# Attention value product: lookahead of the transpose-and-split stage in `weighted`, and the buffers behind it

A Trainium2 kernel in Tile, reviewed for correctness before it was run.

## The reference

~~~python
import math
import jax, jax.numpy as jnp
from jax import lax
import numpy as np
D_MODEL = 1024
BATCH = 1
SEQ = 1024
DEPTH = 1
CHUNK = 64
QBLK = 128
EPS = 1e-6
NEG = -1e30
SSM_WIDTH = D_MODEL
SSM_GROUP = 16
SSM_GROUPS = SSM_WIDTH // SSM_GROUP
SSM_STATE = 64
DT_MIN = 1e-3
DT_MAX = 1e-1
N_HEADS = 8
HEAD_DIM = 128
N_KV_HEADS = 2
Q_PER_KV = N_HEADS // N_KV_HEADS
ATT_WIDTH = N_HEADS * HEAD_DIM
KV_WIDTH = N_KV_HEADS * HEAD_DIM
IDX_HEADS = 16
IDX_DIM = 64
TOPK_MAX = 256
ROPE_THETA = 500000.0
ATT_ROT = HEAD_DIM // 4
IDX_ROT = IDX_DIM // 4
FFN_HIDDEN = -(-8 * D_MODEL // (3 * 256)) * 256
SPLIT_SIZES = (SSM_WIDTH, ATT_WIDTH, KV_WIDTH, KV_WIDTH, IDX_HEADS * IDX_DIM, IDX_DIM, IDX_HEADS, D_MODEL, D_MODEL)
IN_WIDTH = SSM_WIDTH + ATT_WIDTH + 2 * KV_WIDTH + IDX_HEADS * IDX_DIM + IDX_DIM + IDX_HEADS + 2 * D_MODEL
kernel_name = 'hybrid_s5_dsa_gated_block'
def _split_points():
    pts, acc = [], 0
    for s in SPLIT_SIZES[:-1]:
        acc += s
        pts.append(acc)
    return pts
def _rmsnorm(x, g):
    xf = x.astype(jnp.float32)
    y = xf * lax.rsqrt(jnp.mean(xf * xf, axis=-1, keepdims=True) + EPS)
    return (y * g.astype(jnp.float32)).astype(x.dtype)
def _rope_partial(x, pos, rot_dim):
    half = rot_dim // 2
    inv_freq = ROPE_THETA ** (-jnp.arange(half, dtype=jnp.float32) / half)
    ang = pos.astype(jnp.float32)[:, None] * inv_freq[None, :]
    cos = jnp.cos(ang)[:, None, :]
    sin = jnp.sin(ang)[:, None, :]
    xr = x[..., :rot_dim].astype(jnp.float32)
    x1, x2 = xr[..., :half], xr[..., half:]
    rot = jnp.concatenate([x1 * cos - x2 * sin, x1 * sin + x2 * cos], axis=-1).astype(x.dtype)
    return jnp.concatenate([rot, x[..., rot_dim:]], axis=-1)
def _s5_branch(u, a_re, a_im, log_dt, b_re, b_im, c_re, c_im, d_skip, w_glu):
    bsz, L, _ = u.shape
    f32 = jnp.float32
    uf = u.astype(f32).reshape(bsz, L, SSM_GROUPS, SSM_GROUP)
    dt = jnp.exp(log_dt.astype(f32))[:, None]
    ar = a_re.astype(f32)
    ai = a_im.astype(f32)
    mag = jnp.exp(ar * dt)
    lb_re = mag * jnp.cos(ai * dt)
    lb_im = mag * jnp.sin(ai * dt)
    num_re = lb_re - 1.0
    num_im = lb_im
    den = ar * ar + ai * ai
    f_re = (num_re * ar + num_im * ai) / den
    f_im = (num_im * ar - num_re * ai) / den
    bu_re = jnp.einsum('blgc,gpc->lbgp', uf, b_re.astype(f32))
    bu_im = jnp.einsum('blgc,gpc->lbgp', uf, b_im.astype(f32))
    x_re = f_re * bu_re - f_im * bu_im
    x_im = f_re * bu_im + f_im * bu_re
    shp = (L, 1, SSM_GROUPS, SSM_STATE)
    a_s_re = jnp.broadcast_to(lb_re, shp)
    a_s_im = jnp.broadcast_to(lb_im, shp)
    def combine(e1, e2):
        a1r, a1i, b1r, b1i = e1
        a2r, a2i, b2r, b2i = e2
        return (a2r * a1r - a2i * a1i,
                a2r * a1i + a2i * a1r,
                a2r * b1r - a2i * b1i + b2r,
                a2r * b1i + a2i * b1r + b2i)
    _, _, h_re, h_im = lax.associative_scan(combine, (a_s_re, a_s_im, x_re, x_im), axis=0)
    y = (jnp.einsum('lbgp,gcp->blgc', h_re, c_re.astype(f32))
         - jnp.einsum('lbgp,gcp->blgc', h_im, c_im.astype(f32))
         + d_skip.astype(f32) * uf)
    y = jax.nn.gelu(y.reshape(bsz, L, SSM_WIDTH))
    y = y * jax.nn.sigmoid(y @ w_glu.astype(f32))
    return y.astype(u.dtype)
def _dsa_branch(q, k, v, qi, ki, wi, pos):
    bsz, L, _ = q.shape
    f32 = jnp.float32
    k_sel = min(TOPK_MAX, L // 4)
    nblk = L // QBLK
    q = _rope_partial(q.reshape(bsz, L, N_HEADS, HEAD_DIM), pos, ATT_ROT)
    k = _rope_partial(k.reshape(bsz, L, N_KV_HEADS, HEAD_DIM), pos, ATT_ROT)
    v = v.reshape(bsz, L, N_KV_HEADS, HEAD_DIM)
    qi = _rope_partial(qi.reshape(bsz, L, IDX_HEADS, IDX_DIM), pos, IDX_ROT)
    ki = _rope_partial(ki.reshape(bsz, L, 1, IDX_DIM), pos, IDX_ROT)[:, :, 0].astype(f32)
    key_chunk = pos // CHUNK
    def to_blocks(a):
        return jnp.moveaxis(a.reshape((bsz, nblk, QBLK) + a.shape[2:]), 1, 0)
    def block_fn(args):
        qb, qib, wb, qpos = args
        rel = jnp.einsum('bqhd,bsd->bqhs', qib.astype(f32), ki) * (IDX_DIM ** -0.5)
        score = jnp.einsum('bqhs,bqh->bqs', jax.nn.relu(rel), wb.astype(f32) * (IDX_HEADS ** -0.5))
        allowed = key_chunk[None, :] <= (qpos // CHUNK)[:, None]
        score = jnp.where(allowed[None], score, NEG)
        top_val, top_idx = lax.top_k(score, k_sel)
        valid = top_val > 0.5 * NEG
        kg = jax.vmap(lambda kk, ii: kk[ii])(k, top_idx)
        vg = jax.vmap(lambda vv, ii: vv[ii])(v, top_idx)
        qg = qb.reshape(bsz, QBLK, N_KV_HEADS, Q_PER_KV, HEAD_DIM)
        s = jnp.einsum('bqgrd,bqkgd->bqgrk', qg, kg).astype(f32) * (HEAD_DIM ** -0.5)
        s = jnp.where(valid[:, :, None, None, :], s, NEG)
        p = jax.nn.softmax(s, axis=-1).astype(v.dtype)
        o = jnp.einsum('bqgrk,bqkgd->bqgrd', p, vg)
        return o.reshape(bsz, QBLK, ATT_WIDTH)
    out = lax.map(block_fn, (to_blocks(q), to_blocks(qi), to_blocks(wi), pos.reshape(nblk, QBLK)))
    return jnp.moveaxis(out, 0, 1).reshape(bsz, L, ATT_WIDTH)
def setup_inputs(seed: int = 0) -> dict:
    key = jax.random.key(seed)
    ks = jax.random.split(key, 19)
    f32 = jnp.float32
    G, P, C = SSM_GROUPS, SSM_STATE, SSM_GROUP
    def nrm(k, shape, scale):
        return jax.random.normal(k, shape, f32) * scale
    x = nrm(ks[0], (BATCH, SEQ, D_MODEL), 1.0)
    norm1_g = 1.0 + nrm(ks[1], (DEPTH, D_MODEL), 0.02)
    w_in = nrm(ks[2], (DEPTH, D_MODEL, IN_WIDTH), D_MODEL ** -0.5)
    a_re = -0.5 * jnp.exp(nrm(ks[3], (DEPTH, G, P), 0.02))
    a_im = math.pi * jnp.arange(P, dtype=f32) + nrm(ks[4], (DEPTH, G, P), 0.02)
    log_dt = jax.random.uniform(ks[5], (DEPTH, G), f32, math.log(DT_MIN), math.log(DT_MAX))
    b_re = nrm(ks[6], (DEPTH, G, P, C), (2 * C) ** -0.5)
    b_im = nrm(ks[7], (DEPTH, G, P, C), (2 * C) ** -0.5)
    c_re = nrm(ks[8], (DEPTH, G, C, P), P ** -0.5)
    c_im = nrm(ks[9], (DEPTH, G, C, P), P ** -0.5)
    d_skip = nrm(ks[10], (DEPTH, G, C), 1.0)
    w_glu = nrm(ks[11], (DEPTH, SSM_WIDTH, SSM_WIDTH), SSM_WIDTH ** -0.5)
    w_branch_a = nrm(ks[12], (DEPTH, SSM_WIDTH, D_MODEL), SSM_WIDTH ** -0.5)
    w_branch_b = nrm(ks[13], (DEPTH, ATT_WIDTH, D_MODEL), ATT_WIDTH ** -0.5)
    w_out = nrm(ks[14], (DEPTH, D_MODEL, D_MODEL), D_MODEL ** -0.5)
    norm2_g = 1.0 + nrm(ks[15], (DEPTH, D_MODEL), 0.02)
    w_ffn_in = nrm(ks[16], (DEPTH, D_MODEL, 2 * FFN_HIDDEN), D_MODEL ** -0.5)
    w_ffn_out = nrm(ks[17], (DEPTH, FFN_HIDDEN, D_MODEL), FFN_HIDDEN ** -0.5)
    norm_f_g = 1.0 + nrm(ks[18], (D_MODEL,), 0.02)
    return {'x': x, 'norm1_g': norm1_g, 'w_in': w_in, 'a_re': a_re, 'a_im': a_im, 'log_dt': log_dt,
            'b_re': b_re, 'b_im': b_im, 'c_re': c_re, 'c_im': c_im, 'd_skip': d_skip, 'w_glu': w_glu,
            'w_branch_a': w_branch_a, 'w_branch_b': w_branch_b, 'w_out': w_out, 'norm2_g': norm2_g,
            'w_ffn_in': w_ffn_in, 'w_ffn_out': w_ffn_out, 'norm_f_g': norm_f_g}
def reference(x, norm1_g, w_in, a_re, a_im, log_dt, b_re, b_im, c_re, c_im, d_skip, w_glu,
              w_branch_a, w_branch_b, w_out, norm2_g, w_ffn_in, w_ffn_out, norm_f_g):
    L = x.shape[1]
    pos = jnp.arange(L, dtype=jnp.int32)
    split_pts = _split_points()
    for i in range(DEPTH):
        h = _rmsnorm(x, norm1_g[i])
        proj = h @ w_in[i]
        u, q, k, v, qi, ki, wi, ga, gb = jnp.split(proj, split_pts, axis=-1)
        ya = _s5_branch(u, a_re[i], a_im[i], log_dt[i], b_re[i], b_im[i], c_re[i], c_im[i], d_skip[i], w_glu[i])
        yb = _dsa_branch(q, k, v, qi, ki, wi, pos)
        merged = jax.nn.sigmoid(ga) * (ya @ w_branch_a[i]) + jax.nn.sigmoid(gb) * (yb @ w_branch_b[i])
        x = x + merged @ w_out[i]
        h2 = _rmsnorm(x, norm2_g[i])
        g, up = jnp.split(h2 @ w_ffn_in[i], [FFN_HIDDEN], axis=-1)
        x = x + (jax.nn.silu(g) * up) @ w_ffn_out[i]
    return _rmsnorm(x, norm_f_g)
_drawn_inputs = setup_inputs
def setup_inputs(seed=0):
    import zlib
    import numpy as np
    out = dict(_drawn_inputs(seed))
    spreads = {}
    factors = {'norm1_g': 5.656,
     'a_re': 8.0,
     'a_im': 2.877,
     'log_dt': 2.972,
     'b_re': 4.045,
     'b_im': 4.095,
     'c_re': 4.086,
     'c_im': 4.062,
     'norm2_g': 3.934,
     'norm_f_g': 2.908}
    for name, (base, spread) in spreads.items():
        noise = np.random.default_rng([zlib.crc32(name.encode()), seed]).standard_normal(out[name].shape)
        drawn = base * np.exp(spread * noise) if base else spread * noise
        out[name] = __import__('jax').numpy.asarray(drawn.astype(out[name].dtype))
    for name, factor in factors.items():
        out[name] = (out[name] * factor).astype(out[name].dtype)
    return out
~~~

## The kernel before

This version passed the check below.

Parts that the change does not touch are left out, as marked.

~~~python
import math
from contextlib import ExitStack
import concourse.bass as bass
import concourse.tile as tile
from concourse import mybir
from concourse._compat import with_exitstack
F32 = mybir.dt.float32
F32R = mybir.dt.float32r
I32 = mybir.dt.int32
BF16 = mybir.dt.bfloat16
AF = mybir.ActivationFunctionType
OP = mybir.AluOpType
AX = mybir.AxisListType
PSUM = bass.MemoryType.PSUM
P = 128
D = 1024
L = 1024
KT = 8
EPS = 1e-6
NEG = -1e30
TOPK = 256
NA = 4
QSCALE = 1.0 / math.sqrt(128.0)
TINY = 2.0 ** -126
LIM = -4.9999996974480125e+29
FFN = 2816
FT = FFN // P
T_KI, T_V, T_U, T_Q, T_QI, T_GA, T_GB, T_GLU, T_BRA, T_BRB, T_OUT, T_FFN = (
# ... lines 29 to 32 left out
SSV = 5
GPW = 4
YJ = 28
S5R = (2, 3, 3)
RAWT = None
LATE = (3, 2, 1, 0)
FP = (6, 7)
IDXR = (2, 3, 2, 2)
# ... lines 41 to 43 left out
PGB = 4
BRB1 = 4
@with_exitstack
def block_kernel(ctx, tc, xT, gv, wk, wfo, rope, s5s, s5b, s5c, ldt, dsk, cst, cm, out):
    nc = tc.nc
    V, S, G, PE, SP = nc.vector, nc.scalar, nc.gpsimd, nc.tensor, nc.sync
    const = ctx.enter_context(tc.tile_pool(name="const", bufs=1))
    dram = ctx.enter_context(tc.tile_pool(name="dram", bufs=1, space=bass.MemoryType.DRAM))
    wp = ctx.enter_context(tc.tile_pool(name="wp", bufs=2))
    pg = ctx.enter_context(tc.tile_pool(name="pg", bufs=PGB, space=PSUM))
    px = ctx.enter_context(tc.tile_pool(name="px", bufs=8 - PGB, space=PSUM))
    gvt = const.tile([P, 3, KT], F32, name="gvt")
    S.dma_start(out=gvt, in_=gv)
    ones = const.tile([P, 1], F32, name="ones")
    V.memset(ones, 1.0)
    warm = const.tile([P, 1], F32, name="warm")
    S.activation(warm, ones, AF.Copy)
    ident = const.tile([P, P], F32, name="ident")
# ... lines 62 to 67 left out
    def load_w(t, kt=KT, src=None, eng=None):
        raw = wp.tile([P, KT, P], F32, tag="raw", name="raw")
# ... lines 70 to 72 left out
        hi = pool.tile([P, KT, P], F32R, tag="whi", name="whi")
        lo = pool.tile([P, KT, P], F32R, tag="wlo", name="wlo")
# ... lines 75 to 77 left out
    POOLW = G.tensor_copy
    def rstd_bcast(pool, ss, dst, cols, keep=None, pool2=None):
        n = (cols.stop - cols.start) // P
        pp, tag = pool2 or (px, "x")
        sm = pp.tile([P, 512], F32, tag=tag, name="ssm")
# ... lines 83 to 85 left out
        v = pool.tile([P, 8], F32, tag="rs_v", name="rs_v")
        r = pool.tile([P, 8], F32, tag="rs_r", name="rs_r")
        t = pool.tile([P, 8], F32, tag="rs_t", name="rs_t")
# ... lines 89 to 99 left out
        for j0 in range(0, n, 4):
            w = min(4, n - j0)
            bc = pp.tile([P, 512], F32, tag=tag, name="bc")
            for j in range(w):
# ... lines 104 to 107 left out
    ALL = slice(0, L)
    HALVES = [H0, H1]
    off = [0]
    for i in range(2, 8):
        off.append(off[-1] + P * (i + 1))
    mp = tc.alloc_tile_pool(name="mp", bufs=1)
    sc = mp.tile([P, off[-1]], F32, name="sc")
    seg = lambda i: sc[:, off[i - 2]:off[i - 1]]
    rqi = mp.tile([P, KT], F32, name="rqi")
    rq = mp.tile([P, KT], F32, name="rq")
    nrq = mp.tile([P, KT], F32, name="nrq")
    cmz = mp.tile([P, 256], F32, name="cmz")
    V.memset(cmz[:, :P], 0.0)
    S.dma_start(out=cmz[:, P:], in_=cm)
    hp = tc.alloc_tile_pool(name="hp", bufs=1)
    h_hi = hp.tile([P, KT, L], F32R, name="h_hi")
    h_lo = hp.tile([P, KT, L], F32R, name="h_lo")
    rb = hp.tile([P, L], F32, name="rb")
    def head(first_w):
        with tc.tile_pool(name="xp", bufs=1, side="right") as xp:
            ss = [xp.tile([P, L], F32, name=f"ss{j}") for j in range(2)]
            ws = []
            for k in range(KT):
                x = (xp.tile([P, L], F32, tag="x", name="x", bufs=4) if k < 4 else
                     ep.tile([P, L], F32, tag=("eh", "el")[k % 2], name="x"))
                SP.dma_start(out=x, in_=xT[k * P:(k + 1) * P])
                if k < len(first_w):
                    ws.append(load_w(first_w[k]))
                g = gvt[:, 0, k:k + 1]
                S.activation(h_hi[:, k], x, AF.Copy, scale=g)
# ... lines 138 to 149 left out
    kscr = dram.tile([2, 2, P, L], F32R, name="kscr")
    vscr = dram.tile([2, KT, P, 256], F32R, name="vscr")
    qscr = dram.tile([KT, P, 8, 2, P], F32R, name="qscr")
    qiscr = dram.tile([2, 64, 16, 768], F32R, name="qiscr")
    gscr = dram.tile([2, KT, P, L], F32, name="gscr")
    mascr = dram.tile([KT, P, L], F32, name="mascr")
    oscr = dram.tile([2, P, 8, 512], F32R, name="oscr")
    mscr = dram.tile([KT, P, 512], F32, name="mscr")
    x2scr = dram.tile([KT, P, L], F32, name="x2scr")
    hscr = dram.tile([FT, P, L], F32, name="hscr")
    uscr = [dram.tile([8, P, P], F32, name=f"uscr{b}") for b in range(8)]
    yscr = [dram.tile([P, 8, P], F32, name=f"yscr{b}") for b in range(8)]
    ep = tc.alloc_tile_pool(name="ep", bufs=2, side="right")
    tk = tc.alloc_tile_pool(name="tk", bufs=1, side="right")
    ip = tc.alloc_tile_pool(name="ip", bufs=1, side="right")
    ki1 = ip.tile([P, L], F32R, name="ki1")
    ki2 = ip.tile([P, L], F32R, name="ki2")
    wq = ip.tile([P, 6, 16], F32, name="wq")
# ... lines 168 to 170 left out
    def split_rb(hi, lo, ps, c):
        t = ep.tile([P, 512], F32, tag="et", name="et")[:, :c.stop - c.start]
# ... lines 173 to 176 left out
    def gemm(ws, act, evac, chunks=HALVES, pool=None):
        hi, lo = ws
        for c in chunks:
            n = c.stop - c.start
            full = px.tile([P, 512], F32, tag="x", name="gx") if pool else pg.tile([P, 512], F32, tag="g", name="g")
# ... lines 182 to 187 left out
    H = (h_hi, h_lo)
    def hilo(width=L):
        hi = ep.tile([P, L], F32R, tag="eh", name="eh")
        lo = ep.tile([P, L], F32R, tag="el", name="el")
        return hi[:, :width], lo[:, :width]
    def table(tag, k, c):
        t = rp.tile([P, 512], F32, tag=tag, name=tag)[:, :c.stop - c.start]
        S.dma_start(out=t, in_=rope[k, :, c])
        return t
    def job_ki(ws):
        ra = rp.tile([P, L], F32, tag="t3", name="ra")
        def evac(c, ps):
# ... lines 200 to 202 left out
            xs = rp.tile([P, 512], F32, tag="t4", name="xs")
# ... lines 204 to 218 left out
    def job_kn(j, ws, pool=None):
        hi, lo = hilo()
        pw = px.tile([P, 512], F32, tag="x", name="pw") if j == 0 else None
# ... lines 222 to 236 left out
    def rope2(x1, x2, c, s):
        n = x1.shape[1]
        t1 = rp.tile([P, 512], F32, tag="t4", name="t1")[:, :n]
        t2 = rp.tile([P, 512], F32, tag="t5", name="t2")[:, :n]
# ... lines 241 to 246 left out
    QC = [slice(256, 640), slice(640, 1024)]
    def heads_job(base, b1, b2, tab, chunks, w, t0, put):
        def jobs(b):
            xt = rp.tile([P, L], F32, tag=("t2" if b == b1 else "t3"), name="xt")[:, :w]
# ... lines 251 to 275 left out
    def job_u(b):
        o = ep.tile([P, L], F32, tag="eh", name="uo")
# ... lines 278 to 282 left out
    def job_gate(w, m):
        o = ep.tile([P, L], F32, tag="eh", name="go")
# ... lines 285 to 287 left out
    def job_v(d):
        o = ep.tile([P, L], F32, tag="eh", name="vo")
        gemm(load_w(T_V + d), H, lambda c, ps: V.tensor_tensor(o[:, c], ps, rb[:, c], op=OP.mult))
        hi, lo = hilo()
        for c in range(2):
            pv = px.tile([P, 512], F32, tag="x", name="pv")
# ... lines 294 to 304 left out
    def job_idx(h):
        st = ip.tile([P, 768], F32R, tag="st", name="st", bufs=2)
        dm(SP, st, qiscr[:, :, h].rearrange("a d t -> (a d) t"))
        for i in range(2, 8):
            for c in pieces(i):
                n = c.stop - c.start
                ps = px.tile([P, 512], F32, tag="x", name="ips")[:, :n]
# ... lines 312 to 320 left out
    scp = tc.alloc_tile_pool(name="scp", bufs=1, side="right")
    GR = 64
    wr = scp.tile([P, GR, 9], F32, name="wr")
    wi = scp.tile([P, GR, 9], F32, name="wi")
    wfr = scp.tile([P, GR, 8], F32, name="wfr")
    wfs = scp.tile([P, GR, 8], F32, name="wfs")
    r8 = scp.tile([P, GR], F32, name="r8")
    qh = scp.tile([P, GR // 2], F32, name="qh")
    ql = scp.tile([P, GR // 2], F32, name="ql")
    cvec = scp.tile([P, P], F32, name="cvec")
    hpi = scp.tile([P, 1], F32, name="hpi")
    dk = scp.tile([16, GR], F32, name="dk")
    toep = [scp.tile([P, 4, P], F32, name=f"toep{j}") for j in range(2)]
    MAGIC = 12582912.0
    TWO_PI_S = 6.2831850
    def s5_consts():
        tp = sct
        n_t = [0]
        def T():
            n_t[0] += 1
            return tp.tile([P, GR], F32, name=f"c{n_t[0]}")
# ... lines 342 to 344 left out
        MU, AD, SU = OP.mult, OP.add, OP.subtract
        ai2 = tp.tile([P, 2, GR], F32, name="ai2")
# ... lines 347 to 358 left out
        def expm1_parts(x):
            n, r, q, e = T(), T(), T(), T()
            ei = tp.tile([P, GR], I32, name=f"ei{n_t[0]}")
            rnd(n, x, 1.4426950408889634)
            ts(n, n, -126.0, 127.0, OP.max, OP.min)
            stt(r, n, -0.693145751953125, x, MU, AD)
            stt(r, n, -1.42860682030941723e-6, r, MU, AD)
# ... lines 366 to 370 left out
            return q, ei.bitcast(F32)
        dt, x, th = T(), T(), T()
        q, p2 = expm1_parts(ld)
        stt(dt, q, 1.0, p2, AD, MU)
        tt(x, ar, dt, MU)
        tt(th, ai, dt, MU)
        q, p2 = expm1_parts(x)
        mag, em1 = T(), T()
# ... lines 379 to 381 left out
        n, r = T(), T()
        rnd(n, th, 1.0 / (2 * math.pi))
        stt(r, n, -6.28125, th, MU, AD)
        stt(r, n, -C2A, r, MU, AD)
        stt(r, n, -C2B, r, MU, AD)
        rc, s1, s2 = T(), T(), T()
        ts(rc, r, 3.1415925, -3.1415925, OP.min, OP.max)
        S.activation(s1, rc, AF.Sin)
        S.activation(s2, rc, AF.Sin, scale=0.5)
# ... lines 391 to 413 left out
        u1 = tp.tile([P, GR, 4], F32, name="u1")
        u2 = tp.tile([P, GR, 4], F32, name="u2")
# ... lines 416 to 438 left out
        rh = tp.tile([P, GR], F32R, name="rh")
# ... lines 440 to 455 left out
    def s5_angles(b, sp):
        MU, AD, SU = OP.mult, OP.add, OP.subtract
        gt = G.tensor_tensor
        W = [P, 4, P]
        t1, t2 = [sp.tile(W, F32, tag=t, name=t) for t in ("t1", "t2")]
        t3 = sp.tile([P, 4, 9, 16], F32, tag="m2", name="t3").rearrange("p g s c -> p (g s c)")[:, :512]
# ... lines 462 to 468 left out
        gt(t1, t1, t2, op=AD)
        V.tensor_scalar(t1, t1, 0.5, -0.5, op0=OP.min, op1=OP.max)
        S.activation(t2, t1, AF.Abs)
        return t1, t2
    def s5_half(b, hf, sp, U, ang):
        g0 = b * 8 + hf * 4
        gs = slice(g0, g0 + 4)
        MU, AD, SU = OP.mult, OP.add, OP.subtract
        gt = G.tensor_tensor
        W = [P, 4, P]
        def T(tag, bufs=1):
            return sp.tile(W, F32, tag=tag, name=tag, bufs=bufs)
        bco = lambda t, e0, n: t[:, gs, e0:e0 + n, None].to_broadcast([P, 4, n, 16])
        bb = sp.tile([P, 2, 4, 16], F32, tag="bb", name="bb")
        cc = sp.tile([P, 2, 4, 16], F32, tag="cc", name="cc")
# ... lines 484 to 487 left out
        m2 = sp.tile([P, 4, 9, 16], F32, tag="m2", name="m2")
        bt = sp.tile([P, 4, 8, 16], F32, tag="bt", name="bt")
# ... lines 490 to 492 left out
        ct1 = sp.tile([P, 4, 9, 16], F32, tag="ct1", name="ct1", bufs=2)
# ... lines 494 to 497 left out
        pt = px.tile(W, F32, tag="x", name="s5t")
# ... lines 499 to 501 left out
        pk = px.tile(W, F32, tag="x", name="s5k")
        for g in range(4):
            PE.matmul(pk[:16, g], bt[:, g, 7], ct1[:, g, 0:8], start=True, stop=True)
        kt = sp.tile([16, 4, P], F32, tag="kt", name="kt")
        dd = sp.tile([16, 4, 16], F32, tag="dd", name="dd")
# ... lines 507 to 520 left out
        pa = px.tile(W, F32, tag="x", name="s5a")
# ... lines 522 to 536 left out
        py = px.tile(W, F32, tag="x", name="s5y")
# ... lines 538 to 540 left out
        ys = sp.tile(W, F32, tag="ys", name="ys")
# ... lines 542 to 544 left out
    def s5_batch(b, sp):
        U = sp.tile([P, 8, P], F32, tag="U", name="U", bufs=1)
# ... lines 547 to 551 left out
    def topk():
        bits = tk.tile([P, 6], I32, name="bits")
        cand = tk.tile([P, 6], I32, name="cand")
        cnt = tk.tile([P, 6], F32, name="cnt")
        thr = tk.tile([P, 6], F32, name="thr")
        msk = tk.tile([P, 6], I32, name="msk")
        lim = tk.tile([P, 6], F32, name="lim")
        junk = tk.tile([P, L], BF16, name="junk")
        junk2 = tk.tile([P, L], BF16, name="junk2")
        zero = tk.tile([P, 1], F32, name="zero")
# ... lines 562 to 565 left out
            n = P * (j + 3)
            V.tensor_scalar(junk[:, :n], seg(j + 2), t[:, j:j + 1], None, op0=op, op1=OP.add,
                            accum_out=cnt[:, j:j + 1])
        V.memset(thr, 0.0)
        for j in range(6):
            count_v(thr, j)
        V.tensor_scalar(bits, cnt, TOPK - 0.5, -1.0, op0=OP.is_lt, op1=OP.mult)
        yield
        for k in range(30, -1, -1):
            V.tensor_scalar(cand, bits, 1 << k, None, op0=OP.bitwise_xor)
            for j in range(6):
                n = P * (j + 3)
                if j < NA:
                    S.activation(junk2[:, :n], seg(j + 2), AF.Sign, bias=cand.bitcast(F32)[:, j:j + 1], scale=-1.0,
                                 accum_out=cnt[:, j:j + 1])
                else:
                    count_v(cand.bitcast(F32), j, OP.is_lt)
            V.tensor_tensor(msk, cnt, lim, op=OP.is_le)
            V.copy_predicated(bits, msk, cand)
            yield
        t = bits.bitcast(F32)
        V.tensor_scalar(cand, bits, 0x7FFFFFFF, None, op0=OP.bitwise_and)
        V.tensor_scalar(thr, cand.bitcast(F32), 1.25 * 2.0 ** -24, None, op0=OP.mult)
        V.tensor_tensor(thr, thr, t, op=OP.add)
        for j in range(NA):
            count_v(thr, j)
        V.memset(cnt[:, NA:], 0.0)
        V.tensor_scalar(cnt, cnt, TOPK - 0.5, None, op0=OP.is_ge)
        V.tensor_tensor(thr, thr, t, op=OP.subtract)
        V.tensor_tensor(thr, thr, cnt, op=OP.mult)
        V.tensor_tensor(thr, thr, t, op=OP.add)
        V.tensor_scalar(cand, thr.bitcast(I32), 0x7FFFFFFF, None, op0=OP.bitwise_and)
        V.tensor_scalar(cnt, cand.bitcast(F32), TINY, None, op0=OP.is_ge)
        V.tensor_tensor(thr, thr, cnt, op=OP.mult)
        yield
        V.tensor_scalar(thr, thr, LIM, None, op0=OP.max)
        for i in range(7, 1, -1):
            n = P * (i + 1)
            x, t = seg(i), thr[:, i - 2:i - 1]
            eq = ep.tile([P, L], F32, tag="eh", name="eq")
            pre = ep.tile([P, L], F32, tag="el", name="pre")
            V.tensor_scalar(eq[:, :n], x, t, None, op0=OP.is_equal)
            V.tensor_tensor_scan(pre[:, :n], eq[:, :n], zero.to_broadcast([P, n]), 0.0, op0=OP.add, op1=OP.add)
            V.tensor_scalar(x, x, t, None, op0=OP.is_gt, op1=OP.add, accum_out=cnt[:, i - 2:i - 1])
            V.tensor_scalar(cnt[:, i - 2:i - 1], cnt[:, i - 2:i - 1], -1.0, float(TOPK), op0=OP.mult, op1=OP.add)
            V.scalar_tensor_tensor(eq[:, :n], pre[:, :n], cnt[:, i - 2:i - 1], eq[:, :n],
                                   op0=OP.is_le, op1=OP.mult)
            V.scalar_tensor_tensor(x, x, -1.0, eq[:, :n], op0=OP.add, op1=OP.add)
            V.tensor_scalar(x, x, -NEG, None, op0=OP.mult)
            yield
    def job_glu(m, ya):
        def evac(c, ps):
            sg = ep.tile([P, 512], F32, tag="et", name="sg")
            t = ep.tile([P, 512], F32, tag="et", name="yt")
            S.activation(sg, ps, AF.Sigmoid)
            V.tensor_tensor(t, r32(y_hi[:, m, c]), r32(y_lo[:, m, c]), op=OP.add)
            V.tensor_tensor(t, t, sg, op=OP.mult)
            split(ya[0][:, m, c], ya[1][:, m, c], t)
        gemm(load_w(T_GLU + m, eng=POOLW), (y_hi, y_lo), evac)
    def gate_in(w, m, c):
        t = ep.tile([P, L], F32, tag="eh", name="gate")[:, :c.stop - c.start]
        SP.dma_start(out=t, in_=gscr[w, m, :, c])
        S.activation(t, t, AF.Sigmoid)
        return t
    def ksteps(ws, act, c, ps):
        hi, lo = ws
        for k in range(KT):
            PE.matmul(ps, hi[:, k], act[0][:, k, c], start=(k == 0), stop=False)
            PE.matmul(ps, hi[:, k], act[1][:, k, c], start=False, stop=False)
            PE.matmul(ps, lo[:, k], act[0][:, k, c], start=False, stop=(k == KT - 1))
            yield
    def branch_a(ya):
        nxt = load_w(T_BRA, eng=POOLW)
        for m in range(8):
            ws, gt_ = nxt, gate_in(0, m, ALL)
            for c in HALVES:
                ps = pg.tile([P, 512], F32, tag="g", name="g")
                yield from ksteps(ws, ya, c, ps)
                V.tensor_tensor(gt_[:, c], ps, gt_[:, c], op=OP.mult)
                if m < 7 and c is H0:
                    nxt = load_w(T_BRA + m + 1, eng=POOLW)
            SP.dma_start(out=mascr[m], in_=gt_)
    def branch_b(ob, c, put):
        nxt = load_w(T_BRB)
        for m in range(8):
            ws, gt_ = nxt, gate_in(1, m, c)
            ma = ep.tile([P, L], F32, tag="el", name="ma")[:, :512]
            SP.dma_start(out=ma, in_=mascr[m, :, c])
            if m < 7:
                nxt = load_w(T_BRB + m + 1)
            ps = pg.tile([P, 512], F32, tag="g", name="g")
            yield from ksteps(ws, ob, c, ps)
            V.tensor_tensor(gt_, ps, gt_, op=OP.mult)
            V.tensor_tensor(gt_, gt_, ma, op=OP.add)
            put(m, gt_)
    def scores(i, g, kk, at, pr):
        nk = P * (i + 1)
        q = at.tile([P, 4, 2, P], F32R, tag="q", name="q", bufs=2)
        dm(SP, q, qscr[i, :, 4 * g:4 * g + 4])
        mask = cmz[:, P * (1 - i):] if i < 2 else seg(i)
        mx = at.tile([P, 4, 4], F32, tag="mx", name="mx", bufs=2)
        for h in range(4):
            p = at.tile([P, L], F32, tag="p", name="p", bufs=8)
            pc = pieces(i)
            for n, c in enumerate(pc):
                ps = px.tile([P, 512], F32, tag="x", name="sps")[:, :c.stop - c.start]
                PE.matmul(ps, q[:, h, 0], kk[g][0][:, c], start=True, stop=False)
                PE.matmul(ps, q[:, h, 0], kk[g][1][:, c], start=False, stop=False)
                PE.matmul(ps, q[:, h, 1], kk[g][0][:, c], start=False, stop=True)
                V.tensor_tensor_reduce(p[:, c], ps, mask[:, c], scale=1.0,
                                       scalar=(-3e38 if n == 0 else mx[:, h, n - 1:n]),
                                       op0=OP.add, op1=OP.max, accum_out=mx[:, h, n:n + 1])
            n = len(pc)
            V.tensor_scalar(mx[:, h, 2:3], mx[:, h, n - 1:n], nrq[:, i:i + 1], None, op0=OP.mult)
            S.activation(p[:, :nk], p[:, :nk], AF.Exp, bias=mx[:, h, 2:3], scale=rq[:, i:i + 1],
                         accum_out=mx[:, h, 3:4])
            V.reciprocal(mx[:, h, 3:4], mx[:, h, 3:4])
            if h % 2 or i < 4:
                V.tensor_scalar(p[:, :nk], p[:, :nk], mx[:, h, 3:4], None, op0=OP.mult)
            else:
                S.activation(p[:, :nk], p[:, :nk], AF.Copy, scale=mx[:, h, 3:4])
            pr.append(p)
            yield
    def weighted(i, g, vv, at, pr, ob):
        def flip(kb):
            pt = pg.tile([P, 512], F32, tag="g", name="pt")
            for h in range(4):
                PE.transpose(pt[:, h * P:(h + 1) * P], pr[h][:, kb * P:(kb + 1) * P], ident)
            th = at.tile([P, 512], F32R, tag="th", name="th", bufs=2)
            tl = at.tile([P, 512], F32R, tag="tl", name="tl", bufs=2)
            split(th, tl, pt)
            return th, tl
        t = flip(0)
        po = pg.tile([P, 512], F32, tag="g", name="po")
        for kb in range(i + 1):
            nt = flip(kb + 1) if kb < i else None
            th, tl = t
            PE.matmul(po, vv[g][0][:, kb], th, start=(kb == 0), stop=False)
            PE.matmul(po, vv[g][1][:, kb], th, start=False, stop=False)
            PE.matmul(po, vv[g][0][:, kb], tl, start=False, stop=(kb == i))
            t = nt
            yield
        ov = po.rearrange("p (h t) -> p h t", h=4)
        if ob is None:
            sb = ep.tile([P, L], F32R, tag="el", name="sb")
            sh, sl = sb[:, :512], sb[:, 512:]
            split(sh, sl, po)
            for part, t in ((0, sh), (1, sl)):
                dm(SP, oscr[part, :, 4 * g:4 * g + 4, (i - 4) * P:(i - 3) * P],
                   t.rearrange("p (h t) -> p h t", h=4))
        else:
            split(ob[0][:, 4 * g:4 * g + 4, i * P:(i + 1) * P], ob[1][:, 4 * g:4 * g + 4, i * P:(i + 1) * P], ov)
    def attention(units, kk, vv, at, ob):
        prs = [[] for _ in units]
        yield from scores(*units[0], kk, at, prs[0])
        for n, (i, g) in enumerate(units):
            nx = scores(*units[n + 1], kk, at, prs[n + 1]) if n + 1 < len(units) else iter(())
            done = 0
            for kb, _ in enumerate(weighted(i, g, vv, at, prs[n], ob)):
                while done < 4 * (kb + 1) / (i + 1):
                    next(nx, None)
                    done += 1
                yield
    def job_out(m, c, mg, xg, ss):
        xt = ep.tile([P, L], F32, tag="eh", name="xt")[:, :512]
        SP.dma_start(out=xt, in_=xT[m * P:(m + 1) * P, c])
        ps = pg.tile([P, 512], F32, tag="g", name="g")
        drain(ksteps(load_w(T_OUT + m), mg, slice(0, 512), ps))
        t = ep.tile([P, 512], F32, tag="et", name="nt")
        V.tensor_tensor(t, ps, xt, op=OP.add)
        SP.dma_start(out=x2scr[m, :, c], in_=t)
        add_sq(t, ss[:, c], m == 0)
        S.activation(xg[:, m, c], t, AF.Copy, scale=gvt[:, 1, m:m + 1])
    def add_sq(x, ss, first, eng=None):
        if first:
            S.activation(ss, x, AF.Square)
        else:
            sq = ep.tile([P, L], F32, tag="el", name="sq")[:, :x.shape[1]]
            S.activation(sq, x, AF.Square)
            (eng or V).tensor_tensor(ss, ss, sq, op=OP.add)
    def hl(t, k, n=1):
        return t[:, k] if n == 1 else t[:, k:k + n].rearrange("p a b -> p (a b)")
    def ffn_pair(j, B, ft, sm, first, hook=None):
        ra, rw = [wp.tile([P, KT, P], F32, tag="raw", name="raw") if first or t == RAWT else
                  ft.tile([P, KT, P], F32, tag=t, name=t, bufs=2) for t in ("ra", "rw")]
        SP.dma_start(out=ra, in_=wk[T_FFN + j])
        SP.dma_start(out=rw, in_=wk[T_FFN + FT + j])
        a11, a12, a21, a22 = ra[:, :4], ra[:, 4:], rw[:, :4], rw[:, 4:]
        s1, s2, s3, s4 = [sm.tile([P, 4, P], F32, tag=f"s{q}", name=f"s{q}") for q in range(1, 5)]
        G.tensor_tensor(s1, a21, a22, op=OP.add)
        G.tensor_tensor(s2, s1, a11, op=OP.subtract)
        G.tensor_tensor(s3, a11, a21, op=OP.subtract)
        G.tensor_tensor(s4, a12, s2, op=OP.subtract)
        state = {"n": 0}
        def mul(a, b):
            n = state["n"]
            if n % 2 == 0:
                state["w"] = (wp.tile([P, KT, P], F32R, tag="whi", name="whi"),
                              wp.tile([P, KT, P], F32R, tag="wlo", name="wlo"))
            state["n"] += 1
            hi, lo = [t[:, 4 * (n % 2):4 * (n % 2) + 4] for t in state["w"]]
            split(hi, lo, a)
            ps = (px, pg)[n % 2].tile([P, 512], F32, tag="xg"[n % 2], name="pm")
            for k in range(4):
                PE.matmul(ps, hi[:, k], b[:, k], start=(k == 0), stop=False)
                PE.matmul(ps, hi[:, k], b[:, 4 + k], start=False, stop=False)
                PE.matmul(ps, lo[:, k], b[:, k], start=False, stop=(k == 3))
            return ps
        def T(tag):
            return ft.tile([P, 512], F32, tag=tag, name=tag, bufs=2)
        def add(o, a, b):
            V.tensor_tensor(o, a, b, op=OP.add)
            return o
        gate = ep.tile([P, L], F32, tag="eh", name="gate")
        hid = ep.tile([P, L], F32, tag="el", name="hid")
        m1 = T("m1")
        S.copy(m1, mul(a11, B["b11"]))
        u2 = add(T("u2"), mul(s2, B["t2"]), m1)
        u3 = add(T("u3"), mul(s3, B["t3"]), u2)
        m5 = mul(s1, B["t1"])
        u4 = add(T("u4"), m5, u2)
        add(hid[:, H1], m5, u3)
        add(gate[:, H1], mul(s4, B["b22"]), u4)
        if hook:
            hook()
        add(gate[:, H0], mul(a12, B["b21"]), m1)
        add(hid[:, H0], mul(a22, B["t4"]), u3)
        for c in (H1, H0):
            G.tensor_tensor(gate[:, c], gate[:, c], rb2[:, c], op=OP.mult)
            S.activation(gate[:, c], gate[:, c], AF.Silu)
            G.tensor_tensor(gate[:, c], gate[:, c], rb2[:, c], op=OP.mult)
            V.tensor_tensor(hid[:, c], hid[:, c], gate[:, c], op=OP.mult)
        SP.dma_start(out=hscr[j], in_=hid)
    def drain(it):
        for _ in it:
            pass
    w0, w1 = head([T_KI, T_KI + 1])
    sct = tc.alloc_tile_pool(name="sct", bufs=1, side="right")
    rp = tc.alloc_tile_pool(name="rp", bufs=1, side="right")
    job_ki(w0)
    job_kn(0, w1)
    job_kn(1, load_w(T_KI + 2), px)
    job_u(0)
    qi = heads_job(T_QI, 0, 4, 4, QC, 768, 256, put_qi)
    qq = heads_job(T_Q, 0, 1, 2, HALVES, L, 0, put_q)
    for j in qi[:2] + qq[:2]:
        j()
    rp.release()
    s5_consts()
    sct.release()
    wx.append(tc.alloc_tile_pool(name="wx", bufs=1, side="right"))
    sp = tc.alloc_tile_pool(name="sp", bufs=1, side="right")
    U_ = [lambda b=b: job_u(b) for b in range(8)]
    q_ = qq[2:]
    main = qi[2:6] + U_[1:2] + qi[6:] + U_[2:3] + q_[:2] + U_[3:4] + q_[2:4] + U_[4:5] + q_[4:]
    gates = [lambda w=w, m=m: job_gate(w, m) for w in range(2) for m in range(8)]
    vs = [lambda d=d: job_v(d) for d in range(2)]
    main += U_[5:6] + vs[:1] + gates[:2] + U_[6:7] + vs[1:] + gates[2:4] + U_[7:] + gates[4:]
    def chain(*gs):
        for g in gs:
            yield from g
    s5 = chain(*[s5_batch(b, sp) for b in range(8)])
    idx = chain(*[job_idx(h) for h in range(16)])
    tkg = topk()
# ... lines 830 to 832 left out
    def gelu_in():
        for b in range(8):
            yl = ep.tile([P, 8, P], F32, tag="eh", name="yl")
            yg = ep.tile([P, P, 8], F32, tag="el", name="yg")
# ... lines 837 to 841 left out
    for j, f in enumerate(main):
# ... lines 843 to 850 left out
        if j == YJ:
            drain(s5)
            drain(idx)
            sp.release()
            wx.pop().release()
            scp.release()
            ip.release()
            yp = tc.alloc_tile_pool(name="yp", bufs=1, side="right")
            y_hi = yp.tile([P, KT, L], F32R, name="y_hi")
            y_lo = yp.tile([P, KT, L], F32R, name="y_lo")
# ... lines 861 to 865 left out
    yap = tc.alloc_tile_pool(name="yap", bufs=1)
    ya = (yap.tile([P, KT, L], F32R, name="ya_hi"), yap.tile([P, KT, L], F32R, name="ya_lo"))
# ... lines 868 to 874 left out
    at = tc.alloc_tile_pool(name="at", bufs=1, side="right")
    for t_ in ("th", "tl"):
        at.tile([P, 512], F32R, tag=t_, name=t_, bufs=2)
    kk = [[at.tile([P, L], F32R, name=f"kk{g}{part}") for part in range(2)] for g in range(2)]
    vv = [[at.tile([P, KT, P], F32R, name=f"vv{g}{part}") for part in range(2)] for g in range(2)]
    bra = branch_a(ya)
    for _ in range(BRA0):
        next(bra, None)
    early = attention([(i, g) for i in (7, 6, 5, 4) for g in range(2)], kk, vv, at, None)
    def load_kv(g, t, scr):
        for part in range(2):
# ... lines 886 to 896 left out
    op_ = tc.alloc_tile_pool(name="op", bufs=1)
    ob = (op_.tile([P, 8, L], F32R, name="o_hi"), op_.tile([P, 8, L], F32R, name="o_lo"))
# ... lines 899 to 901 left out
    brb = branch_b(ob, H1, lambda m, t: SP.dma_start(out=mscr[m], in_=t))
    for n, _ in enumerate(attention([(i, g) for i in LATE for g in range(2)], kk, vv, at, ob)):
        if n >= BRB0:
            for _ in range(BRB1):
                next(brb, None)
    drain(brb)
    at.release()
    mbp = tc.alloc_tile_pool(name="mbp", bufs=1, side="right")
    map_ = tc.alloc_tile_pool(name="map", bufs=1, side="right")
    def slot(key):
        return pools[key[:-1]].tile([P, KT, 512], F32R, tag="q" + key[-1], name=key)
    pools = {"mb": mbp, "ma": map_}
    mgB = (slot("mb0"), slot("mb1"))
    for m in range(8):
        t = ep.tile([P, 512], F32, tag="et", name="mt")
# ... lines 917 to 922 left out
    xp2 = tc.alloc_tile_pool(name="xp2", bufs=1)
    ss = xp2.tile([P, L], F32, name="ss2")
    rb2 = xp2.tile([P, L], F32, name="rb2")
    cbp = pools["c"] = tc.alloc_tile_pool(name="cbp", bufs=1)
    sm = tc.alloc_tile_pool(name="sm", bufs=1)
    xgp = tc.alloc_tile_pool(name="xgp", bufs=1)
    xg = xgp.tile([P, KT, L], F32, name="xg")
    B = {"b22": slot("c0"), "t3": slot("c1"), "t2": slot("c2")}
    def put(key, k, x):
        split(B[key][:, k], B[key][:, 4 + k], x)
    for m in range(8):
        job_out(m, H1, mgB, xg, ss)
        if m >= 4:
# ... lines 936 to 938 left out
            put("t3", k, xg[:, k, H0])
    rstd_bcast(ep, ss, rb2, H1)
    B["b11"], B["t1"] = slot("mb0"), slot("mb1")
    for k in range(4):
# ... lines 943 to 957 left out
    ft = tc.alloc_tile_pool(name="ft", bufs=1)
    for j in range(FT):
        ffn_pair(j, B, ft, sm, j == 0, None if j else lambda: rstd_bcast(ep, ss, rb2, H0))
    KP, HM = 5, (slice(0, 512), slice(512, 1024))
    K1, K2, KT0 = 0, 2 * KP, 4 * KP
    RS = [r32(slot(key)) for key in ("mb0", "c2", "c1", "mb1", "c0")]
    map_.release()
    mq = tc.alloc_tile_pool(name="mq", bufs=1, side="right")
    ss0 = mq.tile([P, KT, 512], F32, tag="s0", name="s0")
    ss1, raw3 = [mq.tile([P, 2, 512], F32, tag=t, name=t) for t in ("s1", "raw3")]
    bh3, bl3 = [mq.tile([P, 2, 512], F32R, name=t) for t in ("bh3", "bl3")]
# ... lines 969 to 974 left out
    def paced(ins, queue):
        q = queues[queue]
        if q:
            tc.add_manual_dep(ins.ins, q[-1].ins.name,
                              mybir.DependencyInfo(mybir.DependencyClass.NoSync, mybir.DependencyReason.DATA),
                              reason="paced")
        q.append(ins)
    def load(out, in_):
        paced(SP.dma_start(out=out, in_=in_), "load")
# ... lines 984 to 990 left out
    def raw_w(k0, kp, mh):
        t = (raw3 if n_raw[0] % 3 == 2 else
             two(wp.tile([P, KT, P], F32, tag="raw", name="raw")))
# ... lines 994 to 996 left out
    def rings():
# ... lines 998 to 1000 left out
        a = [two(pool.tile([P, KT, P], F32R, tag=t, name=t)) for t in ("whi", "wlo")]
        if n < 2:
            b = [two(ft.tile([P, KT, P], F32R, tag=t, name=t, bufs=2)) for t in ("ra", "rw")]
        elif n % 3 == 1:
            b = [bh3, bl3]
        else:
            b = [ep.tile([P, L], F32R, tag=t, name=t).rearrange("p (a b) -> p a b", a=2) for t in ("eh", "el")]
# ... lines 1008 to 1010 left out
    AD, SU = OP.add, OP.subtract
# ... lines 1012 to 1040 left out
    def bank(x):
        return [(px if x else pg).tile([P, 512], F32, tag="gx"[x], name="pm") for _ in range(4)]
# ... lines 1043 to 1053 left out
    ORDER = (2, 1, 5, 6, 3, 7, 4)
    steps = [(p, kp) for p in ORDER for kp in range(KP)]
    ready, wz, x2 = [], [], []
    def ahead(n):
        while len(ready) < min(n, len(steps)):
            ready.append(prep(*steps[len(ready)]))
    def fetch(n):
        if n < KP:
# ... lines 1062 to 1083 left out
    def tail_in(q):
        if q == 0:
            tact.append(slot("c0"))
            twt.append(mq.tile([P, KT, 512], F32R, tag="s0", name="tw"))
        raw = (wp.tile([P, KT, P], F32, tag="raw", name="raw") if q % 2 else
               mq.tile([P, 2, 512], F32, tag="s1", name="traw")).rearrange("p a b -> p (a b)")
# ... lines 1090 to 1093 left out
    def fout(c, m):
        ps = pg.tile([P, 512], F32, tag="g", name="g")[:, :c.stop - c.start]
# ... lines 1096 to 1102 left out
        acc(m, c, ps)
    nt = []
    def finish(c):
        if not nt or c is HB[0]:
            nt.append(r32(slot(("mb1", "mb0")[len(nt)])))
        o = nt[0] if c is H1 else nt[1][:, :, c]
        for k in range(KT):
            g = gvt[:, 2, k:k + 1]
# ... lines 1111 to 1118 left out
    HB = (slice(0, 256), slice(256, 512))
# ... lines 1120 to 1129 left out
    xr = tc.alloc_tile_pool(name="xr", bufs=1)
    x2 += [xr.tile([P, L], F32, name=f"x2_{m}") for m in range(8)]
    wz.append(tc.alloc_tile_pool(name="wz", bufs=1))
    for t_ in ("whi", "wlo"):
        wz[0].tile([P, KT, P], F32R, tag=t_, name=t_)
    X1 = bank(1)
    Y = None
    pend = []
    for n, (p, kp) in enumerate(steps):
        if kp == 0:
            if p in (2, 5):
                Y = bank(0)
# ... lines 1142 to 1151 left out
        if pend:
            pend.pop(0)()
        if 24 <= n < 28:
            tail_in(n - 24)
        if p == 4 and kp == 1:
            rstd_bcast(ep, ss, rb2, H1, pool2=(pg, "g"))
            finish(H1)
        if kp == KP - 1:
# ... lines 1160 to 1164 left out
    tail(HB[0])
    rstd_bcast(ep, ss, rb2, HB[0])
    tail(HB[1], lambda: finish(HB[0]))
    rstd_bcast(ep, ss, rb2, HB[1])
    finish(HB[1])
    wz[0].release()
# ... lines 1171 to 1174 left out
    xp2.release()
    ep.release()
_COLS = {"u": 0, "q": 1024, "k": 2048, "v": 2304, "qi": 2560, "ki": 3584, "wi": 3648, "ga": 3664, "gb": 4688}
def lay_out(inputs):
# ... lines 1179 to 1182 left out
    C = _COLS
# ... lines 1184 to 1198 left out
    big = np.concatenate(mats, axis=1)
    nt = big.shape[1] // 128
    wk = np.ascontiguousarray(big.reshape(8, 128, nt, 128).transpose(2, 1, 0, 3))
    wfo = np.ascontiguousarray(a["w_ffn_out"][0].reshape(22, 128, 1024))
    xT = np.ascontiguousarray(a["x"][0].T)
# ... lines 1204 to 1233 left out
def kernel(**inputs):
# ... lines 1235 to 1239 left out
    aps = [nc.dram_tensor("in_" + n, v.shape, mybir.dt.from_np(v.dtype), kind="ExternalInput").ap()
           for n, v in arrays.items()]
    o = nc.dram_tensor("out_yT", (D, L), F32, kind="ExternalOutput").ap()
# ... lines 1243 to 1247 left out
~~~

## The change

The P·V stage of attention transposes each 128-key block of probabilities on TensorE, splits it into high and low F32R parts, and multiplies by V. The change prepares two blocks ahead of the one being multiplied instead of one, so TensorE waits less for the split. The third live pair of split buffers is not new memory. Every third flip borrows the two slots of the existing `ep` tag `et`, and the other flips keep the double-buffered `th`/`tl` of the `at` pool.

~~~diff
--- before.py
+++ after.py
@@ -685,26 +685,28 @@
             else:
                 S.activation(p[:, :nk], p[:, :nk], AF.Copy, scale=mx[:, h, 3:4])
             pr.append(p)
             yield
+    n_fl = [0]
     def weighted(i, g, vv, at, pr, ob):
         def flip(kb):
             pt = pg.tile([P, 512], F32, tag="g", name="pt")
             for h in range(4):
                 PE.transpose(pt[:, h * P:(h + 1) * P], pr[h][:, kb * P:(kb + 1) * P], ident)
-            th = at.tile([P, 512], F32R, tag="th", name="th", bufs=2)
-            tl = at.tile([P, 512], F32R, tag="tl", name="tl", bufs=2)
+            n_fl[0] += 1
+            th, tl = ([at.tile([P, 512], F32R, tag=t, name=t, bufs=2) for t in ("th", "tl")] if n_fl[0] % 3 else
+                      [ep.tile([P, 512], F32R, tag="et", name=t) for t in ("th", "tl")])
             split(th, tl, pt)
             return th, tl
-        t = flip(0)
+        fl = [flip(kb) for kb in range(min(2, i + 1))]
         po = pg.tile([P, 512], F32, tag="g", name="po")
         for kb in range(i + 1):
-            nt = flip(kb + 1) if kb < i else None
-            th, tl = t
+            if kb + 2 <= i:
+                fl.append(flip(kb + 2))
+            th, tl = fl.pop(0)
             PE.matmul(po, vv[g][0][:, kb], th, start=(kb == 0), stop=False)
             PE.matmul(po, vv[g][1][:, kb], th, start=False, stop=False)
             PE.matmul(po, vv[g][0][:, kb], tl, start=False, stop=(kb == i))
-            t = nt
             yield
         ov = po.rearrange("p (h t) -> p h t", h=4)
         if ob is None:
             sb = ep.tile([P, L], F32R, tag="el", name="sb")
~~~

## The check

The check is the build for the chip, then a run in the instruction-level simulator with its race detector on. The run must end, and the outputs must be finite and agree with the reference within bounds. The ways it can end:

A. it passes
B. a data race: two accesses to the same memory (SBUF, PSUM or DRAM) that nothing orders, a PSUM bank conflict among them
C. a semaphore race: a wait that different increments can meet, or an increment or clear that is not ordered with a wait and can change what the wait sees
D. deadlock or hang: instructions wait on each other for ever, whether the build finds the cycle, the simulator stops, or the run times out
E. NaN or inf turns up in an output or on the way
F. wrong values: finite, but they differ from the reference by more than the check allows
G. a read of memory that was never written or still holds another tile's data, or an access out of bounds
H. the build refuses the kernel: no space, an operand or instruction that the hardware rules do not allow, or a check of the builder such as low-precision accumulation
I. the chip stops the program with an error

## The review, before the run

**Split buffers `th`/`tl`.** `split(th, tl, pt)` writes them and the three matmuls into `po` read them.
- Trip `kb` appends flip `kb+2`, then pops flip `kb` and multiplies. At most three flips (`kb`, `kb+1`, `kb+2`) are live in program order.
- `n_fl[0] % 3` sends counts 1 and 2 to `at`, 3 to `et`, 4 and 5 to `at`, and so on. Any three consecutive flips hold exactly two `at` pairs and one `et` pair.
- `at` has `bufs=2` for each tag. `ep` was allocated with `bufs=2`, so the `et` pair fills both of its slots.
- Flip n+3 reuses flip n's storage. It is issued on the trip after the one that multiplies flip n, so program order is feasible.

**Unit boundaries.** `n_fl` runs on across units and from the early attention into the late one. Early flips number 2·(8+7+6+5)=52 and late flips 2·(4+3+2+1)=20. A unit pops all i+1 of its flips before the next unit starts, so the phase of the counter does not matter.

**Short units.** For i=0, `range(min(2, i + 1))` makes one flip, nothing is appended, and one is popped. For i=1 there are two flips and two pops. For i=7 there are two, then six more at kb=0..5, which makes eight. The largest index is `kb+2 <= i`, so the slice of `pr[h]` stays inside the `nk` columns that `scores` wrote.

**Other users of `et`.** The ones visible are `split_rb`, `job_glu`, the `mt` loads after attention, and `job_out`.
- `job_glu` fills `ya`, which `branch_a` needs. Each call uses up its own `et` tiles.
- `branch_a` and `branch_b`, which interleave with attention, take only `eh` and `el` from `ep`.
- No visible generator keeps an `et` tile across a yield.
- The shape is `[P, 512]` at four bytes, the same as the other users, so the tag does not grow. Mixed F32 and F32R under one tag is already done with `eh` and `el`.

**PSUM tag `g`, four slots.** The first-write order in a unit is now pt0, pt1, pt2, po, pt3 and so on. Each `pt` is released by its split, which does not read `po`; it may wait for split buffers, whose readers are earlier in the code. In program order the most held at once is one `pt`, one `po`, and one open `ps` from a branch generator: three of four. If the scheduler runs flips early, the order within the tag still lets every earlier `pt` be released by earlier work. No slot cycle was found.

**Accumulation groups.** The Trainium skill page "PSUM — Partial Sum Buffer" says a starting matmul clears written bits over its whole bank, in the quadrants it writes. `po` has its own bank, so transposes issued between its matmuls cannot disturb it. The four transposes sharing a `pt` accumulate nothing.

**Probability tiles.** `prs[n]` holds all four heads before `weighted` starts. The first unit uses `yield from scores`, and later ones reach `done == 4` by the last trip. Tag `p` has eight slots for two units. Earlier flips only release them sooner.

**Ordering.** All tiles come from tracked pools, so semaphores for the reuse of `et` between the splits, TensorE and later DMAs are generated. The diff adds no manual semaphore or raw address.

**Operand rules and values.** The `et` tiles for this use are declared F32R and written by the same `split`. The matmul order over `kb` and the `start`/`stop` flags are unchanged, so the sums are the same. The old variable `t` is gone and the later `for part, t in ...` binds its own.

**Space and lifetime.** `ep` lives until the end of the kernel and nothing new is allocated.

**Least trusted place.** The borrowed `et` pair takes both slots of its tag. An `et` tile held open in an omitted part during attention, or a temporary of that tag inside `split`, would block it. The visible calls make this unlikely: `job_glu` already holds two `et` tiles (`sg` and `t`), with `t` still the input when it calls `split`.

Chances: A 93%, B 1%, C 0.5%, D 3%, E 0.3%, F 0.7%, G 0.5%, H 0.9%, I 0.1%.

Forecast: A

## The result

The version passed the check. It also gave the right result on a Trainium2 chip.

## Which parts matter

Each of these was run through the same check:

- the change without its part at lines 694 to 702 (from `th = at.tile([P, 512], F32R, tag="th", name="th", bufs=2)`) of the kernel before: gave wrong values ("output 0 (1, 1024, 1024): relative error 1.130e+00 (under 2e-2 is asked for); farthest at (0, 957, 487): 8.91296672821045 for -8.875626564025879")

## Why

**Storage for three live flips.** Trip `kb` appends flip `kb+2` and then multiplies flip `kb`, so three flips can be live in code order. The selector `if n_fl[0] % 3 else` sends counts 1, 2, 4, 5, 7, 8 to `at` and 3, 6, 9 to tag `et`.

`th` and `tl` have two slots each in `at`, and `et` has two slots that one pair fills. Flip 4 therefore takes flip 1's slots, flip 5 takes flip 2's, and flip 6 takes flip 3's: three back in code order. Flip n+3 stands in the code after the three matmuls that read flip n, so every wait for a slot points backward. The framework orders the new write after those reads.

A slip here would be `% 2`, or keeping every flip in `at`. Flip `kb+2` (with `% 2`, each flip sent to `et`) would then want flip `kb`'s slots, whose readers come later in the code. Those matmuls do not depend on split `kb+2` and could still be issued, so at the least the second stage of lookahead would be lost for those flips. Whether it would still build is not run.

**Pairing of block and value.** `fl.pop(0)` returns flip `kb` in the same trip that uses `vv[g][0][:, kb]`. For i=7 there are two flips before the loop and six inside it, against eight pops. For i=0 there is one of each.

The run with a part left out bears on this. The hunk starts at line 685, so lines 694 to 702 run from the old `th = at.tile` to the old `th, tl = t`. Restoring them while the rest of the change stays leaves `t = flip(0)` and `nt = flip(kb + 1) if kb < i else None`, but the hand-over `t = nt` is gone. Every trip then multiplies V of block `kb` by the probabilities of block 0.

Nothing in that misuses memory, and the run duly ended with finite wrong values: "relative error 1.130e+00 (under 2e-2 is asked for)". The farthest element is at token 957, which is in query block 7, where seven of eight key blocks would be mispaired. The run shows that the hand-over matters. It does not test the slot count.

**The borrowed tag.** Both `et` slots are held from a third flip's split until its matmuls. The generators interleaved with attention, `branch_a` and `branch_b`, take `eh` and `el` from `ep`, and so does the `sb` tile at a unit's end. The other visible users of `et` do not yield while holding it. An `et` tile kept across a yield by an interleaved generator would have taken one of the two slots the pair needs.

**PSUM tag `g`.** It has four banks. For i of 3 or more the first writes run pt0, pt1, pt2, po, pt3. Each `pt` is freed by its split, which waits on `th`/`tl` slots whose readers are earlier in the code. In code order one `pt`, `po` and an open branch `ps` make three of four.

**Probability tiles.** The flip index never exceeds i, so each slice of `pr[h]` lies inside the `nk` columns that `scores` wrote. All four heads are in `prs[n]` before `weighted` begins.

**Numerics.** The order of `kb`, the `start`/`stop` flags and the F32R split are as before.

**Not settled.** No run isolates the modulo-3 choice, the `et` loan or the depth of two. No timing is shown, so any gain is not run. The body of `split` is left out, so its own temporaries are judged only by the pass.

## On a chip

The version also gave the right result on a Trainium2 chip, so what stays open is other inputs, repeated runs and the speed that the longer lookahead was to bring, none of which is shown. The Trainium skill page "PSUM — Partial Sum Buffer" says the hardware does not arbitrate when two engines meet in one bank and quadrant. A clean chip run therefore rests on the generated ordering between transposes, splits and matmuls in the code.

## The review in hindsight

The forecast of A was right. The deciding step was the slot count: "Any three consecutive flips hold exactly two `at` pairs and one `et` pair", followed by "It is issued on the trip after the one that multiplies flip n". Together these make every wait of one flip for another flip's slots a wait on earlier code.

The sentence "Trip `kb` appends flip `kb+2`, then pops flip `kb` and multiplies" covered the pairing, and the counts for i=0, 1 and 7 agree with it. That is the property the run with a part left out broke, by losing the hand-over of the next pair.

One argument is weaker than it reads. The review uses `job_glu` as a sign that `split` takes no `et` temporary, because it "already holds two `et` tiles (`sg` and `t`)". But the last read of `sg` is `V.tensor_tensor(t, t, sg, op=OP.mult)`, before the call to `split`, so its slot may be free by then. That call does not rule out a temporary. The review did mark the place as its least trusted, but against a temporary inside `split` it gave no other argument.

## What to carry to other kernels

When a software pipeline is made one stage deeper, count live buffers in code order and check that each reuse lands on a buffer whose last reader is already behind it. When slots are borrowed from another tag, list every user of that tag that can be interleaved, and check that none holds it across a yield or takes it while the borrowed slots are held. Check the hand-over variable as well: the run here that mixed the old loop with the new one's missing `t = nt` ended normally and gave finite, wrong values.
